# A change to a kernel

A Trainium2 kernel in raw Bass for eight cores. Each change is traced through the code before it is run; then its result is given, and at the end why.

## The inputs

From the reference program:

~~~python
D_MODEL = 1024
BATCH = 4
SEQ = 8192
DEPTH = 1
ATTN_HEADS = 8
HEAD_DIM = 64
ATTN_QK_WIDTH = ATTN_HEADS * 2 * HEAD_DIM
ATTN_V_WIDTH = ATTN_HEADS * 2 * HEAD_DIM
ATTN_WIDTH = ATTN_V_WIDTH
CONV_WIDTH = D_MODEL
CONV_K = 3
N_BRANCHES = 2
NUM_BUCKETS = 32
MAX_DISTANCE = 128
Q_BLOCK = 128
DEEPNORM_ALPHA = (2.0 * DEPTH) ** 0.25
DEEPNORM_BETA = (8.0 * DEPTH) ** -0.25
LN_EPS = 1e-5
RMS_EPS = 1e-5
NEG_INF = -1e30
IN_WIDTHS = [ATTN_QK_WIDTH, ATTN_QK_WIDTH, ATTN_V_WIDTH, ATTN_WIDTH,
             CONV_WIDTH, CONV_WIDTH, CONV_WIDTH, CONV_WIDTH]
IN_SPLITS = [int(s) for s in np.cumsum(IN_WIDTHS)[:-1]]
IN_TOTAL = int(sum(IN_WIDTHS))
kernel_name = "hybrid_diffattn_shortconv_gated_merge"
def setup_inputs(seed: int = 0) -> dict:
    key = jax.random.key(seed)
    ks = jax.random.split(key, 24)
    f32 = jnp.float32
    d = D_MODEL
    x = jax.random.normal(ks[0], (BATCH, SEQ, d), f32)
    c = jax.random.normal(ks[1], (BATCH, d), f32)
    w_ada = jax.random.normal(ks[2], (DEPTH, d, 3 * d), f32) * (d ** -0.5) * 0.1
    b_ada = jax.random.normal(ks[3], (DEPTH, 3 * d), f32) * 0.02
    col_scale = [1.0, 1.0, DEEPNORM_BETA, 1.0, 1.0, 1.0, DEEPNORM_BETA, 1.0]
    pieces = [jax.random.normal(kk, (DEPTH, d, wdt), f32) * (d ** -0.5) * sc
              for kk, wdt, sc in zip(jax.random.split(ks[4], len(IN_WIDTHS)), IN_WIDTHS, col_scale)]
    w_in = jnp.concatenate(pieces, axis=-1)
    lambda_q1 = jax.random.normal(ks[5], (DEPTH, HEAD_DIM), f32) * 0.1
    lambda_k1 = jax.random.normal(ks[6], (DEPTH, HEAD_DIM), f32) * 0.1
    lambda_q2 = jax.random.normal(ks[7], (DEPTH, HEAD_DIM), f32) * 0.1
    lambda_k2 = jax.random.normal(ks[8], (DEPTH, HEAD_DIM), f32) * 0.1
    subln_gain = 1.0 + 0.02 * jax.random.normal(ks[9], (DEPTH, 2 * HEAD_DIM), f32)
    rel_bias = jax.random.normal(ks[10], (NUM_BUCKETS, ATTN_HEADS), f32) * 0.3
    conv_w = jax.random.normal(ks[11], (DEPTH, CONV_K, CONV_WIDTH), f32) * (CONV_K ** -0.5)
    w_branch = jax.random.normal(ks[12], (DEPTH, N_BRANCHES, ATTN_WIDTH, d), f32) * (ATTN_WIDTH ** -0.5) * DEEPNORM_BETA
    w_gate = jax.random.normal(ks[13], (DEPTH, d, N_BRANCHES * d), f32) * (d ** -0.5)
    b_gate = jax.random.normal(ks[14], (DEPTH, N_BRANCHES * d), f32) * 0.1
    w_out = jax.random.normal(ks[15], (DEPTH, d, d), f32) * (d ** -0.5) * DEEPNORM_BETA
    ln_gain = 1.0 + 0.02 * jax.random.normal(ks[16], (DEPTH, d), f32)
    ln_bias = 0.02 * jax.random.normal(ks[17], (DEPTH, d), f32)
    return {"x": x, "c": c, "w_ada": w_ada, "b_ada": b_ada, "w_in": w_in,
            "lambda_q1": lambda_q1, "lambda_k1": lambda_k1, "lambda_q2": lambda_q2, "lambda_k2": lambda_k2,
            "subln_gain": subln_gain, "rel_bias": rel_bias, "conv_w": conv_w, "w_branch": w_branch,
            "w_gate": w_gate, "b_gate": b_gate, "w_out": w_out, "ln_gain": ln_gain, "ln_bias": ln_bias}
~~~

## The kernel

This version passes the check below. Parts that the changes do not touch are left out, as marked.

~~~python
import math
from contextlib import ExitStack
import numpy as np
import concourse.bass as bass
import concourse.mybir as mybir
from concourse.bass_utils import run_bass_kernel_spmd
F32 = mybir.dt.float32
BF16 = mybir.dt.bfloat16
ALU = mybir.AluOpType
AF = mybir.ActivationFunctionType
AX = mybir.AxisListType
D = 1024
S = 8192
NCORES = 8
LN_EPS = 1e-5
RMS_EPS = 1e-5
LAMBDA_INIT = 0.8 - 0.6 * math.exp(0.0)
ALPHA = 2.0 ** 0.25
NF = 512
class _Op:
    __slots__ = ("eng", "fn", "dma", "deps", "need", "sem", "val", "prev", "idx")
class Sched:
    NP = 12
    def __init__(self, nc, es):
        self.nc = nc
        self.es = es
        self.sem = {}
        self.cnt = {}
# ... lines 29 to 33 left out
        self.waited = {}
        self.ops = []
        self.n = 0
        self.fam = {}
        self.alias = {}
        self.touched = set()
    @staticmethod
    def family(k):
        return (k if isinstance(k, str) else k[0]).rstrip("0123456789")
    def add(self, eng, fn, reads=(), writes=(), dma=False):
        op = _Op()
        op.eng, op.fn, op.dma = eng, fn, dma
        op.need, op.sem, op.val, op.prev = False, None, None, 0
        op.idx = self.n
        self.n += 1
        cand = []
        wset = set(writes)
        for k in reads:
            if k in wset:
                continue
            w = self.lastw.get(k)
            if w is not None:
                cand.append(w)
        for k in wset:
            w = self.lastw.get(k)
            if w is not None:
                cand.append(w)
            cand.extend(self.readers.get(k, ()))
        for k in list(reads) + list(wset):
            if k in self.touched:
                continue
            self.touched.add(k)
            f = self.family(k)
            self.fam.setdefault(f, []).append(k)
            for g in self.alias.get(f, ()):
                for k2 in self.fam.get(g, ()):
                    w = self.lastw.get(k2)
                    if w is not None:
                        cand.append(w)
                    cand.extend(self.readers.get(k2, ()))
        latest = {}
        deps = []
        seen = set()
        for d in cand:
            if id(d) in seen:
                continue
            seen.add(id(d))
            if d.dma:
                deps.append(d)
                continue
            if d.eng == "pe" and eng == "pe" and not dma:
                continue
            cur = latest.get(d.eng)
            if cur is None or d.idx > cur.idx:
                latest[d.eng] = d
        for d in latest.values():
            d.need = True
            deps.append(d)
        op.deps = deps
        for k in wset:
            self.lastw[k] = op
            self.readers[k] = []
        for k in reads:
            if k not in wset:
                self.readers.setdefault(k, []).append(op)
        self.ops.append(op)
        return op
    def dma(self, eng, out, in_, reads=(), writes=()):
        return self.add(eng, lambda e: e.dma_start(out=out, in_=in_), reads, writes, dma=True)
    def _pool(self, q):
        if q not in self.dpool:
            self.dpool[q] = [self.es.enter_context(self.nc.semaphore(f"d_{q}_{i}")) for i in range(self.NP)]
            self.dval[q] = [0] * self.NP
            self.dcnt[q] = 0
        return self.dpool[q]
    def run(self):
        nc = self.nc
        ops, self.ops = self.ops, []
        for op in ops:
            if op.dma:
                pool = self._pool(op.eng)
                i = self.dcnt[op.eng]
                self.dcnt[op.eng] += 1
                slot = i % self.NP
                op.sem = pool[slot]
                op.prev = self.dval[op.eng][slot]
                self.dval[op.eng][slot] += 16
                op.val = self.dval[op.eng][slot]
            elif op.need:
                if op.eng not in self.sem:
                    self.sem[op.eng] = self.es.enter_context(nc.semaphore(f"s_{op.eng}"))
                    self.cnt[op.eng] = 0
                self.cnt[op.eng] += 1
                op.sem = self.sem[op.eng]
# ... lines 128 to 132 left out
        def mk(e):
            def body(eng):
                waited = sched.waited.setdefault(e, {})
                for op in by.get(e, ()):
                    w = {}
# ... lines 138 to 147 left out
                    for k, (sem, val) in w.items():
                        if waited.get(k, 0) < val:
                            eng.wait_ge(sem, val)
                            waited[k] = val
                    ins = op.fn(eng)
# ... lines 153 to 156 left out
                if e in sched.dpool:
                    for slot, sem in enumerate(sched.dpool[e]):
                        v = sched.dval[e][slot]
                        k = id(sem)
                        if v > 0 and waited.get(k, 0) < v:
                            eng.wait_ge(sem, v)
                            waited[k] = v
            return body
# ... lines 165 to 170 left out
class Mem:
    def __init__(self, nc, sc):
        self.nc, self.sc = nc, sc
        self.cur = 0
        self.dead = []
    class Scope:
        def __init__(self, mem):
            self.mem = mem
        def __enter__(self):
            self.es = ExitStack()
            self.base = self.mem.cur
            self.live = []
            return self
        def __exit__(self, *a):
            self.mem.dead += self.live
            self.mem.cur = self.base
            self.es.close()
        def __call__(self, name, shape, dt=F32):
# ... lines 189 to 200 left out
            return self.es.enter_context(m.nc.sbuf_tensor(name, list(shape), dt))
    def scope(self):
        return Mem.Scope(self)
def MM(out, lhsT, rhs, start=True, stop=True):
    return lambda e: e.matmul(out, lhsT, rhs, start=start, stop=stop)
def TR(out, in_, idn):
    return lambda e: e.transpose(out, in_, idn)
def ACTV(out, in_, func, bias=None, scale=None):
    kw = {}
    if bias is not None:
        kw["bias"] = bias
    if scale is not None:
        kw["scale"] = scale
    return lambda e: e.activation(out, in_, func, **kw)
def TT(out, in0, in1, op):
    return lambda e: e.tensor_tensor(out, in0, in1, op)
def TS(out, in0, s1, s2, op0, op1=None):
    if op1 is None:
        return lambda e: e.tensor_scalar(out, in0, s1, None, op0)
    return lambda e: e.tensor_scalar(out, in0, s1, s2, op0, op1)
def STT(out, in0, scalar, in1, op0, op1):
    return lambda e: e.scalar_tensor_tensor(out, in0, scalar, in1, op0, op1)
def CP(out, in_):
    return lambda e: e.tensor_copy(out, in_)
def MSET(out, v):
    return lambda e: e.memset(out, v)
def build_nc():
    nc = bass.Bass("TRN2", target_bir_lowering=False)
    def din(name, shape, dt=F32):
        return nc.dram_tensor(name, list(shape), dt, kind="ExternalInput").ap()
# ... lines 231 to 253 left out
    out = nc.dram_tensor("out", [4096, D], F32, kind="ExternalOutput").ap()
    skind = "Internal"
    kT_scr = nc.dram_tensor("kT_scr", [8, 128, S], BF16, kind=skind).ap()
    v_scr = nc.dram_tensor("v_scr", [8, 128, 64, 130], BF16, kind=skind).ap()
    qT_scr = nc.dram_tensor("qT_scr", [8, 128, 4096], BF16, kind=skind).ap()
    uT_scr = nc.dram_tensor("uT_scr", [8, 128, 8, 512], BF16, kind=skind).ap()
    o_scr = nc.dram_tensor("o_scr", [4096, D], BF16, kind=skind).ap()
    ya_scr = nc.dram_tensor("ya_scr", [8, 128, 8, 512], BF16, kind=skind).ap()
    yc_scr = nc.dram_tensor("yc_scr", [8, 128, 8, 512], BF16, kind=skind).ap()
    fp_scr_t = nc.dram_tensor("fp_scr", [8, NF], F32, kind=skind)
    fp_scr = fp_scr_t.ap()
    with ExitStack() as es:
        sc = Sched(nc, es)
        mem = Mem(nc, sc)
        PS = [es.enter_context(nc.psum_tensor(f"ps{i}", [128, 1024], F32)) for i in range(4)]
        PSB = [p.bitcast(BF16) for p in PS]
        def bk(i, h=None):
            if h is None:
                return [("ps", i, 0), ("ps", i, 1)]
            return [("ps", i, h)]
        def pv(b, n=512):
            return PS[b[0]][:, b[1] * 512: b[1] * 512 + n]
        psrot = [4]
        def next_bank():
            i = psrot[0] % 8
            psrot[0] += 1
            return (i // 2, i % 2)
        ev = [0]
        def evac(out_ap, in_ap, reads, writes, scale=None, bias=None):
            ev[0] += 1
            if ev[0] % 2 == 0:
                if scale is None:
                    sc.add("dve", CP(out_ap, in_ap), reads=reads, writes=writes)
                elif bias is None:
                    sc.add("dve", TS(out_ap, in_ap, scale, None, ALU.mult), reads=reads, writes=writes)
                else:
                    sc.add("dve", TS(out_ap, in_ap, scale, bias, ALU.mult, ALU.add), reads=reads, writes=writes)
            else:
                if scale is None:
                    sc.add("act", ACTV(out_ap, in_ap, AF.Copy), reads=reads, writes=writes)
                elif bias is None:
                    sc.add("act", ACTV(out_ap, in_ap, AF.Copy, scale=scale), reads=reads, writes=writes)
                else:
                    sc.add("act", ACTV(out_ap, in_ap, AF.Identity, bias=bias, scale=scale), reads=reads, writes=writes)
        def bn(out_ap, in_ap, reads, writes):
            sc.add("dve", lambda e: e.bn_stats(out_ap, in_ap), reads=reads, writes=writes)
        def bna(out_ap, in_ap, reads, writes):
            sc.add("dve", lambda e: e.bn_aggr(out_ap, in_ap), reads=reads, writes=writes)
        def wsrc(w, c0, n=256):
            return w[:, c0:c0 + n].rearrange("(k p) c -> p k c", p=128)
        sp_ = es.enter_context(mem.scope())
# ... lines 305 to 311 left out
        gain08 = sp_("gain08", [128, 128])
        uTh = sp_("uTh", [128, 8, 128], BF16)
        hmask = sp_("hmask", [128, 128])
        TPb = sp_("TPb", [128, 8, 4, 64], BF16)
# ... lines 316 to 318 left out
        QORD = [0, 11, 1, 10, 2, 9, 3, 15, 4, 14, 5, 13, 6, 12, 7, 8]
        UORD = [x_ for y_ in range(8) for x_ in (15 - y_, y_)]
        with mem.scope() as sba:
# ... lines 322 to 337 left out
            with mem.scope() as sb0:
# ... lines 339 to 351 left out
                def ld_x(t):
                    s = t % 2
                    sc.dma("sp", xt[s][:], x_kv[t * 512:(t + 1) * 512, :].rearrange("(a p) d -> p a d", p=128),
                           writes=[("xt", s)])
# ... lines 356 to 359 left out
                def ld_ada(k):
                    sc.dma("sp", ringf[k % 4], w_ada[k * 128:(k + 1) * 128, 0:2048], writes=ringk[k % 4])
# ... lines 362 to 365 left out
                def pump_wa(n):
                    for _ in range(n):
                        if wq_a:
                            dst_, key_, base_, c0_ = wq_a.pop(0)
                            s_ = ctr[0] % 2
                            ctr[0] += 1
                            sc.dma("sp", stg[s_][:], wsrc(w_in, base_ + c0_), writes=[("stgA", s_)])
                            if s_ == 0:
                                sc.add("act", ACTV(dst_[:, :, c0_:c0_ + 256], stg[s_][:], AF.Copy), reads=[("stgA", s_)],
                                       writes=[(key_, c0_ // 256)])
                            else:
                                sc.add("dve", CP(dst_[:, :, c0_:c0_ + 256], stg[s_][:]), reads=[("stgA", s_)],
                                       writes=[(key_, c0_ // 256)])
# ... lines 379 to 406 left out
                sc.add("act", ACTV(fps[:], PS[2][0:8, 0:NF], AF.Exp, bias=nrb[:, 0:1]), reads=["nrb"],
                       writes=bk(2, 0) + ["fps"])
                sc.dma("act", fp_scr, fps[:], reads=["fps"], writes=["fp_scr"])
                for hf in range(2):
                    for dl in range(2):
                        sc.dma("act", TPf[64 * hf:64 * hf + 64, :, dl, :],
                               bass.AP(fp_scr_t, hf * 256 + 128 * (1 - dl), [[1, 64], [NF, 8], [1, 64]]),
                               reads=["fp_scr"], writes=[("TPf", hf, dl)])
                def ln_stats(s):
                    for a in range(4):
                        for hh in range(2):
                            bn(stats[s][:, a, hh * 6:(hh + 1) * 6], xt[s][:, a, hh * 512:(hh + 1) * 512],
                               [("xt", s)], [("stats", s, a, hh)])
                        bna(mv[s][:, a, :], stats[s][:, a, :], [("stats", s, a, 0), ("stats", s, a, 1)], [("mv", s, a)])
                    sc.add("dve", TS(rstd[s][:], mv[s][:, :, 1], LN_EPS, None, ALU.add),
                           reads=[("mv", s, a) for a in range(4)], writes=[("rstd", s)])
                    sc.add("pool", TT(rstd[s][:], rstd[s][:], mhalf[:, 0:4], ALU.pow), reads=["mhalf"],
                           writes=[("rstd", s)])
                    for a in range(4):
                        sc.add("dve", TS(xn[s][:, a, :], xt[s][:, a, :], mv[s][:, a, 0:1], rstd[s][:, a:a + 1],
                                         ALU.subtract, ALU.mult),
                               reads=[("xt", s), ("mv", s, a), ("rstd", s)], writes=[("xn", s, a)])
                ln_stats(0)
                for k in range(8):
                    for cb in range(4):
                        sc.add("pe", MM(PS[cb // 2][:, (cb % 2) * 512:(cb % 2 + 1) * 512], crep[:, k, :],
                                        ringf[k % 4][:, cb * 512:(cb + 1) * 512], start=(k == 0), stop=(k == 7)),
                               reads=ringk[k % 4] + ["crep"], writes=bk(cb // 2, cb % 2))
                    if k < 4:
                        ld_ada(k + 4)
                    if k in (0, 1):
                        pump_wa(1)
                for i in range(2):
                    sc.add("dve", TT(prod[:], PS[i][:].rearrange("p (b x) -> p b x", b=8),
                                     bass.AP(ident_f, 0, [[128, 128], [0, 8], [1, 128]]), ALU.mult),
                           reads=["ident_f"], writes=bk(i) + ["prod"])
                    sc.add("dve", (lambda o_, i_: lambda e: e.reduce_sum(o_, i_, AX.X))(modc[:, 8 * i:8 * i + 8], prod[:]),
                           reads=["prod"], writes=[("modc", i)])
                    sc.add("dve", TT(modc[:, 8 * i:8 * i + 8], modc[:, 8 * i:8 * i + 8], bac[:, 8 * i:8 * i + 8], ALU.add),
                           reads=["bac"], writes=[("modc", i)])
                sc.add("dve", TS(scale1[:], modc[:, 8:16], 1.0, None, ALU.add), reads=[("modc", 1)], writes=["scale1"])
                mk_ = [("modc", 0), "scale1"]
                pump_wa(2)
                ld_x(1)
                sc.add("dve", MSET(TPb[:, :, 0, :], 0.0), writes=["TPb0"])
                sc.add("dve", MSET(TPb[:, :, 3, :], 1.0), writes=["TPb3"])
            qsb = sba("qsb", [128, 8, 512], BF16)
            vsb = [sba(f"vsb{i}", [128, 4, 8, 130], BF16) for i in range(2)]
            def ln_uT(s):
                for dmc in range(8):
                    b = next_bank()
                    for a in range(4):
                        sc.add("pe", TR(PSB[b[0]][:, b[1] * 1024 + a * 128: b[1] * 1024 + (a + 1) * 128],
                                        xn[s][:, a, dmc * 128:(dmc + 1) * 128], ident[:]),
                               reads=[("xn", s, a), "ident"], writes=bk(*b))
                    evac(uT[s][:, dmc, :], PSB[b[0]][:, b[1] * 1024: b[1] * 1024 + 512],
                         reads=mk_, writes=bk(*b) + [("uT", s, dmc)],
                         scale=scale1[:, dmc:dmc + 1], bias=modc[:, dmc:dmc + 1])
            KT, VT, QT = [None, None], [None, None], [None, None]
            def load_piece(h, pc):
                hs = h % 2
                sc.dma("sp", QT[hs][:, pc * 1024:(pc + 1) * 1024], qT_scr[h][:, pc * 1024:(pc + 1) * 1024],
                       reads=[("qT_scr", 2 * pc), ("qT_scr", 2 * pc + 1)], writes=[("QT", hs, pc)])
                sc.dma("sp", KT[hs][:, pc * 2048:(pc + 1) * 2048], kT_scr[h][:, pc * 2048:(pc + 1) * 2048],
                       reads=[("kT_scr", t) for t in range(4 * pc, 4 * pc + 4)], writes=[("KT", hs, pc)])
                sc.dma("sp", VT[hs][:, pc * 16:(pc + 1) * 16, :], v_scr[h][:, pc * 16:(pc + 1) * 16, :],
                       reads=[("v_scr", t, a) for t in range(4 * pc, 4 * pc + 4) for a in range(4)],
                       writes=[("VT", hs, pc)])
# ... lines 475 to 551 left out
            with mem.scope() as sbh:
# ... lines 553 to 556 left out
                for hh in range(2):
                    bn(sth[:, hh * 6:(hh + 1) * 6], xh[:, hh * 512:(hh + 1) * 512], ["xh"], [("sth", hh)])
                bna(mvh[:], sth[:], [("sth", 0), ("sth", 1)], ["mvh"])
                sc.add("dve", TS(rsh[:], mvh[:, 1:2], LN_EPS, None, ALU.add), reads=["mvh"], writes=["rsh"])
                sc.add("pool", TT(rsh[:], rsh[:], mhalf[:, 0:1], ALU.pow), reads=["mhalf"], writes=["rsh"])
                a_tile(12)
                sc.add("dve", TS(xhn[:], xh[:], mvh[:, 0:1], rsh[:, 0:1], ALU.subtract, ALU.mult),
                       reads=["xh", "mvh", "rsh"], writes=["xhn"])
                a_tile(13)
                for dmc in range(8):
                    b = next_bank()
                    sc.add("pe", TR(PSB[b[0]][:, b[1] * 1024: b[1] * 1024 + 128], xhn[:, dmc * 128:(dmc + 1) * 128],
                                    ident[:]),
                           reads=["xhn", "ident"], writes=bk(*b))
                    evac(uTh[:, dmc, :], PSB[b[0]][:, b[1] * 1024: b[1] * 1024 + 128], reads=mk_,
                         writes=bk(*b) + [("uTh", dmc)], scale=scale1[:, dmc:dmc + 1], bias=modc[:, dmc:dmc + 1])
                a_tile(14)
            a_last = a_tile
        s1 = es.enter_context(mem.scope())
        wX = s1("wX", [128, 32768], BF16)
        wXv = wX[:].rearrange("p (k c) -> p k c", k=8)
        uTc = [s1(f"uTc{i}", [128, 8, 512], BF16) for i in range(2)]
        stgW = s1("stgW", [128, 8, 256])
        with mem.scope() as sbb:
            KT[0] = sbb("KT0", [128, S], BF16)
            VT[0] = sbb("VT0", [128, 64, 130], BF16)
            QT[0] = sbb("QT0", [128, 4096], BF16)
            NPB = 7
            PB = [sbb(f"PB{i}", [128, 2, 2, 256], BF16) for i in range(NPB)]
            for fam_, old_ in (("KT", ("xt",)), ("VT", ("xt", "stgA")), ("QT", ("stgA",))):
                assert sc.alias[fam_] == set(old_), (fam_, sc.alias[fam_])
            for pc in range(3):
                load_piece(0, pc)
            a_last(15)
            load_piece(0, 3)
            QT[1] = sbb("QT1", [128, 4096], BF16)
            KT[1] = sbb("KT1", [128, S], BF16)
            VT[1] = sbb("VT1", [128, 64, 130], BF16)
            NE = 4
            RL = [sbb(f"RL{i}", [128, 2, 2]) for i in range(NE)]
            NR = [sbb(f"NR{i}", [128, 2]) for i in range(NE)]
            T2 = [sbb(f"TX{i}", [128, 2, 128]) for i in range(NE)]
            XO = [sbb(f"XO{i}", [128, 2, 128]) for i in range(NE)]
            BS = [sbb(f"BS{i}", [128, 2, 6]) for i in range(NE)]
            MV = [sbb(f"MV{i}", [128, 2, 2]) for i in range(NE)]
            MQ = [sbb(f"MQ{i}", [128, 2]) for i in range(NE)]
            ON = [sbb(f"ON{i}", [128, 2, 128], BF16) for i in range(NE)]
            LAG = 2
            units = []
            post = {}
            strip = 0
            for h in range(8):
                for jj in (QORD if h == 0 else UORD):
                    for u in range(2 * jj + 2):
                        units.append((h, jj, u, strip))
                    last = len(units) - 1
                    for n_, nm in ((2, "x"), (3, "b"), (4, "o")):
                        post.setdefault(last + LAG + n_ - 1, []).append((nm, h, jj, strip))
                    strip += 1
            NU = len(units)
            def stage1(n):
                h, jj, u, st = units[n]
                s = n % 2
                hs = h % 2
                c0 = 128 if u == 2 * jj + 1 else 0
                qs = slice(jj * 256 + c0, (jj + 1) * 256)
                for a in range(2):
                    kb = 2 * u + a
                    for m in range(2):
                        rows = slice(64 * m, 64 * m + 64)
                        sc.add("pe", MM(PS[s][:, m * 512 + a * 256 + c0:m * 512 + a * 256 + 256],
                                        KT[hs][rows, kb * 128:(kb + 1) * 128], QT[hs][rows, qs]),
                               reads=[("KT", hs, kb // 16), ("QT", hs, jj // 4)], writes=bk(s, m))
            def stage2(n):
                h, jj, u, st = units[n]
                s = n % 2
                if jj == 14 and u == 4 and h + 1 < 8:
                    for pc in range(4):
                        load_piece(h + 1, pc)
                p = n % NPB
                pk = [("PB", p)]
                c0 = 128 if u == 2 * jj + 1 else 0
                src = PS[s][:].rearrange("p (m a x) -> p m a x", m=2, a=2)
                dst = PB[p][:].rearrange("p a m x -> p m a x")
                sc.add("act", ACTV(dst[:, :, :, c0:256], src[:, :, :, c0:256], AF.Exp), reads=[], writes=bk(s) + pk)
                tk = ["TPb", "TPb0", "TPb3"]
                if u == 2 * jj - 1:
                    tab = bass.AP(TPb, h * 256 + 128, [[2048, 128], [0, 2], [1, 64]])
                    o_ = PB[p][:, 1, :, 0:64]
                    sc.add("dve", TT(o_, o_, tab, ALU.mult), reads=tk, writes=pk)
                elif u >= 2 * jj:
                    w = 192 if u == 2 * jj else 128
                    tab = bass.AP(TPb, h * 256 + 64, [[2048, 128], [-64, 2], [0, 2], [1, w]])
                    o_ = PB[p][:, :, :, c0:c0 + w]
                    sc.add("dve", TT(o_, o_, tab, ALU.mult), reads=tk, writes=pk)
            def pvmm(n):
                h, jj, u, st = units[n]
                hs, p, e = h % 2, n % NPB, 2 + st % 2
                for c in range(2):
                    if c == 0 and u == 2 * jj + 1:
                        continue
                    for m in range(2):
                        for a in range(2):
                            kb = 2 * u + a
                            sc.add("pe", MM(PS[e][:, c * 512 + m * 129:c * 512 + m * 129 + 129],
                                            PB[p][:, a, m, c * 128:(c + 1) * 128], VT[hs][:, kb, 0:129],
                                            start=(kb == 0 and m == 0), stop=(m == 1 and kb == 4 * jj + 1 + 2 * c)),
                                   reads=[("PB", p), ("VT", hs, kb // 16)], writes=bk(e, c))
            def finish(nm, h, jj, st):
                e = st % NE
                pe_ = 2 + st % 2
                acc = [[PS[pe_][:, c * 512 + m * 129:c * 512 + m * 129 + 129] for m in range(2)] for c in range(2)]
                if nm == "x":
                    dens = bass.AP(PS[pe_], 128, [[1024, 128], [512, 2], [129, 2]])
                    sc.add("dve", (lambda o_, i_: lambda en: en.reciprocal(o_, i_))(RL[e][:], dens),
                           reads=[], writes=bk(pe_) + [("RL", e)])
                    sc.add("dve", TS(NR[e][:], RL[e][:, :, 1], neglam[:, 0:1], None, ALU.mult),
                           reads=[("RL", e), "neglam"], writes=[("NR", e)])
                    for c in range(2):
                        sc.add("dve", TS(T2[e][:, c, :], acc[c][1][:, 0:128], NR[e][:, c:c + 1], None, ALU.mult),
                               reads=[("NR", e)], writes=bk(pe_, c) + [("TX", e, c)])
                        sc.add("dve", STT(XO[e][:, c, :], acc[c][0][:, 0:128], RL[e][:, c, 0:1], T2[e][:, c, :],
                                          ALU.mult, ALU.add),
                               reads=[("RL", e), ("TX", e, c)], writes=bk(pe_, c) + [("XO", e, c)])
                elif nm == "b":
                    for c in range(2):
                        bn(BS[e][:, c, :], XO[e][:, c, :], [("XO", e, c)], [("BS", e, c)])
                        bna(MV[e][:, c, :], BS[e][:, c, :], [("BS", e, c)], [("MV", e, c)])
                    sc.add("dve", STT(MQ[e][:], MV[e][:, :, 0], 1.0, MV[e][:, :, 0], ALU.mult, ALU.mult),
                           reads=[("MV", e, 0), ("MV", e, 1)], writes=[("MQ", e)])
                    sc.add("dve", STT(MQ[e][:], MQ[e][:], RMS_EPS, MV[e][:, :, 1], ALU.add, ALU.add),
                           reads=[("MV", e, 0), ("MV", e, 1)], writes=[("MQ", e)])
                    sc.add("pool", TT(MQ[e][:], MQ[e][:], mhalf[:, 0:2], ALU.pow), reads=["mhalf"], writes=[("MQ", e)])
                elif nm == "o":
                    for c in range(2):
                        sc.add("dve", STT(ON[e][:, c, :], XO[e][:, c, :], MQ[e][:, c:c + 1], gain08[:], ALU.mult, ALU.mult),
                               reads=[("XO", e, c), ("MQ", e), "gain08"], writes=[("ON", e, c)])
                    sc.dma("sp", o_scr[jj * 256:(jj + 1) * 256, h * 128:(h + 1) * 128].rearrange("(c p) d -> p c d", c=2),
                           ON[e][:], reads=[("ON", e, 0), ("ON", e, 1)], writes=[("o_scr", jj // 2, h, jj % 2)])
            xq = list(range(16))
            def x_cast(i):
                sc.add("dve", CP(wXv[:, :, i * 256:(i + 1) * 256], stgW[:]), reads=["stgW"], writes=[("wX", i)])
            def x_load(i):
                sc.dma("sp", stgW[:], wsrc(w_in, 4096 + i * 256), writes=["stgW"])
            def ld_u(j):
                sc.dma("sp", uTc[j % 2][:], uT_scr[j], reads=[("uT_scr", j)], writes=[("uTc", j % 2)])
            stage1(0)
            stage1(1)
            for n in range(NU + LAG + 12):
                if n < NU:
                    stage2(n)
                if 0 <= n - LAG < NU:
                    pvmm(n - LAG)
                if n + 2 < NU:
                    stage1(n + 2)
                for f_ in post.get(n, []):
                    finish(*f_)
                if n >= 200 and (n - 200) % 100 == 0 and (n - 200) // 100 <= 16:
                    i = (n - 200) // 100
                    if i > 0:
                        x_cast(i - 1)
                    if i < 16:
                        x_load(i)
                if n in (1900, 1950):
                    ld_u((n - 1900) // 50)
        s2 = es.enter_context(mem.scope())
        wza = s2("wza", [128, 8, 1024], BF16)
        W1 = s2("Wa", [128, 8, 4, 512], BF16)
        oT = s2("oT", [128, 4, D], BF16)
        psrot[0] = 0
        def mm8(b, w3, wkey, rhs_list, rkeys, n=512):
            for k in range(8):
                sc.add("pe", MM(pv(b, n), w3(k), rhs_list[k], start=(k == 0), stop=(k == 7)),
                       reads=rkeys + [wkey], writes=bk(*b))
        def wxc(c0):
            return (lambda k: wXv[:, k, c0:c0 + 128]), ("wX", c0 // 256)
        y_blocks = [(wza[:, :, i * 256:(i + 1) * 256], ("wza", i), w_in, 3072 + i * 256) for i in range(4)]
        srcs = [(w_gate, 0), (w_gate, 1024), (w_branch[0], 0), (w_branch[1], 0)]
        for i in range(2):
            for ty in range(4):
                y_blocks.append((W1[:, :, ty, i * 256:(i + 1) * 256], ("Wa", ty, i), srcs[ty][0], srcs[ty][1] + i * 256))
        def ld_o(j):
            sc.dma("sp", oT[:], o_scr[j * 512:(j + 1) * 512, :].rearrange("(a p) c -> p a c", p=128),
                   reads=[("o_scr", j, h, o) for h in range(8) for o in range(2)], writes=["oT"])
# ... lines 741 to 750 left out
            def halo(cb):
                b1 = next_bank()
                mm8(b1, *wxc(1024 + cb * 128), hl, hk, n=128)
                b2 = next_bank()
                mm8(b2, *wxc(2048 + cb * 128), hl, hk, n=128)
                sc.add("dve", TT(vh[:, cb, :], pv(b1, 128), hmask[:], ALU.mult), reads=["hmask"],
                       writes=bk(*b1) + [("vh", cb)])
                sc.add("dve", TT(vh[:, cb, :], pv(b2, 128), vh[:, cb, :], ALU.mult), reads=[],
                       writes=bk(*b2) + [("vh", cb)])
# ... lines 760 to 838 left out
            def z_load():
                if nld[0] < len(z_blocks):
                    q = nld[0]
                    nld[0] += 1
                    sc.dma("sp", stgs[q % 3], wsrc(z_blocks[q][2], z_blocks[q][3]), writes=[stgk[q % 3]])
# ... lines 844 to 856 left out
            def ld_c(j):
                sc.dma("sp", yc[:], yc_scr[j], reads=[("yc_scr", j)], writes=["ycy"])
# ... lines 859 to 944 left out
def _bucket(n):
    if n < 16:
        return n
    v = np.log(np.float32(n) / np.float32(16.0)) / np.float32(math.log(128 / 16)) * np.float32(16.0)
    return min(16 + int(np.float32(v)), 31)
# ... lines 950 to 988 left out
    for core in range(NCORES):
# ... lines 990 to 1011 left out
def out_rows(core):
    return np.arange(S).reshape(64, 2, 64)[:, core % 2].reshape(-1)
_NC_CACHE = {}
def kernel(**inputs):
    if "nc" not in _NC_CACHE:
        _NC_CACHE["nc"] = build_nc()
    nc = _NC_CACHE["nc"]
    maps = make_in_maps(inputs)
    res = run_bass_kernel_spmd(nc, maps, core_ids=list(range(NCORES)))
    outp = np.empty((4, S, D), np.float32)
    for core in range(NCORES):
        b, half = core // 2, core % 2
        o = np.asarray(res.results[core]["out"]).reshape(64, 64, D)
        outp[b].reshape(64, 2, 64, D)[:, half] = o
    return outp
~~~

## The check

Each version is built for the chip and then run in the instruction-level simulator with its race detector on. The run must end, and the outputs must be finite and agree with the reference within bounds. A version can fail by a data race, a semaphore race, a deadlock, NaN or inf, wrong values, a read of memory that it has not written, or a refusal by the build. The simulator fills memory that was never written with NaN and refuses most reads of bytes that still belong to an earlier tile.

## Change 1, to the kernel above

~~~diff
--- before.py
+++ after.py
@@ -40,7 +40,7 @@
     @staticmethod
     def family(k):
         return (k if isinstance(k, str) else k[0]).rstrip("0123456789")
-    def add(self, eng, fn, reads=(), writes=(), dma=False):
+    def add(self, eng, fn, reads=(), writes=(), dma=False, behind=None):
         op = _Op()
         op.eng, op.fn, op.dma = eng, fn, dma
         op.need, op.sem, op.val, op.prev = False, None, None, 0
@@ -89,6 +89,9 @@
         for d in latest.values():
             d.need = True
             deps.append(d)
+        if behind is not None:
+            behind.need = True
+            deps.append(behind)
         op.deps = deps
         for k in wset:
             self.lastw[k] = op
@@ -265,8 +268,10 @@
     with ExitStack() as es:
         sc = Sched(nc, es)
         mem = Mem(nc, sc)
-        PS = [es.enter_context(nc.psum_tensor(f"ps{i}", [128, 1024], F32)) for i in range(4)]
-        PSB = [p.bitcast(BF16) for p in PS]
+        PSA = es.enter_context(nc.psum_tensor("ps", [128, 4096], F32))
+        PSAB = PSA.bitcast(BF16)
+        PS = [PSA[:, i * 1024:(i + 1) * 1024] for i in range(4)]
+        PSB = [PSAB[:, i * 2048:(i + 1) * 2048] for i in range(4)]
         def bk(i, h=None):
             if h is None:
                 return [("ps", i, 0), ("ps", i, 1)]
@@ -437,7 +442,7 @@
                     if k in (0, 1):
                         pump_wa(1)
                 for i in range(2):
-                    sc.add("dve", TT(prod[:], PS[i][:].rearrange("p (b x) -> p b x", b=8),
+                    sc.add("dve", TT(prod[:], PS[i].rearrange("p (b x) -> p b x", b=8),
                                      bass.AP(ident_f, 0, [[128, 128], [0, 8], [1, 128]]), ALU.mult),
                            reads=["ident_f"], writes=bk(i) + ["prod"])
                     sc.add("dve", (lambda o_, i_: lambda e: e.reduce_sum(o_, i_, AX.X))(modc[:, 8 * i:8 * i + 8], prod[:]),
@@ -581,8 +586,8 @@
             KT[0] = sbb("KT0", [128, S], BF16)
             VT[0] = sbb("VT0", [128, 64, 130], BF16)
             QT[0] = sbb("QT0", [128, 4096], BF16)
-            NPB = 7
-            PB = [sbb(f"PB{i}", [128, 2, 2, 256], BF16) for i in range(NPB)]
+            NPB = 5
+            PB = [sbb(f"PB{i}", [128, 4, 448], BF16) for i in range(NPB)]
             for fam_, old_ in (("KT", ("xt",)), ("VT", ("xt", "stgA")), ("QT", ("stgA",))):
                 assert sc.alias[fam_] == set(old_), (fam_, sc.alias[fam_])
             for pc in range(3):
@@ -592,95 +597,131 @@
             QT[1] = sbb("QT1", [128, 4096], BF16)
             KT[1] = sbb("KT1", [128, S], BF16)
             VT[1] = sbb("VT1", [128, 64, 130], BF16)
-            NE = 4
+            NE = 3
             RL = [sbb(f"RL{i}", [128, 2, 2]) for i in range(NE)]
             NR = [sbb(f"NR{i}", [128, 2]) for i in range(NE)]
-            T2 = [sbb(f"TX{i}", [128, 2, 128]) for i in range(NE)]
-            XO = [sbb(f"XO{i}", [128, 2, 128]) for i in range(NE)]
+            AC = [sbb(f"AC{i}", [128, 2, 258]) for i in range(NE)]
             BS = [sbb(f"BS{i}", [128, 2, 6]) for i in range(NE)]
             MV = [sbb(f"MV{i}", [128, 2, 2]) for i in range(NE)]
             MQ = [sbb(f"MQ{i}", [128, 2]) for i in range(NE)]
             ON = [sbb(f"ON{i}", [128, 2, 128], BF16) for i in range(NE)]
             LAG = 2
+            for i in range(NPB):
+                sc.add("pool", MSET(PB[i][:, :, 0:64], 0.0), writes=[("PB", i)])
+            POS3 = {(0, 0): 0, (1, 0): 256, (0, 1): 512, (1, 1): 768, (2, 0): 1024, (2, 1): 1280}
+            ORD3 = [(2, 0), (0, 1), (0, 0), (1, 1), (1, 0), (2, 1)]
+            POSD = {(3, 0): 0, (0, 0): 64, (1, 0): 320, (2, 0): 512, (1, 1): 640, (2, 1): 832, (3, 1): 960, (0, 1): 1024}
+            ORDD = [(2, 0), (0, 1), (0, 0), (1, 1), (1, 0), (2, 1), (3, 0), (3, 1)]
             units = []
             post = {}
             strip = 0
             for h in range(8):
                 for jj in (QORD if h == 0 else UORD):
-                    for u in range(2 * jj + 2):
-                        units.append((h, jj, u, strip))
+                    nb = 4 * jj
+                    sizes = [3] * (nb // 3) if nb % 3 == 0 else (
+                        [3] * (nb // 3) + [2] if nb % 3 == 2 else [3] * (nb // 3 - 1) + [2, 2])
+                    k0 = 0
+                    for u, sz_ in enumerate(sizes):
+                        units.append((h, jj, u, strip, k0, sz_))
+                        k0 += sz_
+                    units.append((h, jj, len(sizes), strip, k0, 4))
                     last = len(units) - 1
-                    for n_, nm in ((2, "x"), (3, "b"), (4, "o")):
-                        post.setdefault(last + LAG + n_ - 1, []).append((nm, h, jj, strip))
+                    for n_, nm in ((0, "a"), (1, "x"), (2, "b"), (3, "o")):
+                        post.setdefault(last + LAG + n_, []).append((nm, h, jj, strip))
                     strip += 1
             NU = len(units)
+            def piece(jj, k0, nb, i, m):
+                x0 = 64 * i if nb == 4 else 0
+                return (POSD if nb == 4 else POS3)[i, m], x0, 256 - x0
+            RUN = {2: 256, 3: 384, 4: 320}
+            def col(nb, pos):
+                return 448 * (pos // RUN[nb]) + 64 + pos % RUN[nb]
             def stage1(n):
-                h, jj, u, st = units[n]
+                h, jj, u, st, k0, nb = units[n]
                 s = n % 2
                 hs = h % 2
-                c0 = 128 if u == 2 * jj + 1 else 0
-                qs = slice(jj * 256 + c0, (jj + 1) * 256)
-                for a in range(2):
-                    kb = 2 * u + a
-                    for m in range(2):
-                        rows = slice(64 * m, 64 * m + 64)
-                        sc.add("pe", MM(PS[s][:, m * 512 + a * 256 + c0:m * 512 + a * 256 + 256],
-                                        KT[hs][rows, kb * 128:(kb + 1) * 128], QT[hs][rows, qs]),
-                               reads=[("KT", hs, kb // 16), ("QT", hs, jj // 4)], writes=bk(s, m))
+                held = None
+                for i, m in (ORDD if nb == 4 else [o_ for o_ in ORD3 if o_[0] < nb]):
+                    kb = k0 + i
+                    pos, x0, w = piece(jj, k0, nb, i, m)
+                    rows = slice(64 * m, 64 * m + 64)
+                    bnk = 3 * s + pos // 512
+                    op_ = sc.add("pe", MM(PSA[:, 1536 * s + pos:1536 * s + pos + w],
+                                          KT[hs][rows, kb * 128:(kb + 1) * 128],
+                                          QT[hs][rows, jj * 256 + x0:(jj + 1) * 256]),
+                                 reads=[("KT", hs, kb // 16), ("QT", hs, jj // 4)], writes=bk(bnk // 2, bnk % 2),
+                                 behind=held if (i, m) == ((1, 1) if nb == 4 else (2, 1)) else None)
+                    if (i, m) == (2, 0):
+                        held = op_
             def stage2(n):
-                h, jj, u, st = units[n]
+                h, jj, u, st, k0, nb = units[n]
                 s = n % 2
-                if jj == 14 and u == 4 and h + 1 < 8:
+                if jj == 14 and u == 3 and h + 1 < 8:
                     for pc in range(4):
                         load_piece(h + 1, pc)
                 p = n % NPB
                 pk = [("PB", p)]
-                c0 = 128 if u == 2 * jj + 1 else 0
-                src = PS[s][:].rearrange("p (m a x) -> p m a x", m=2, a=2)
-                dst = PB[p][:].rearrange("p a m x -> p m a x")
-                sc.add("act", ACTV(dst[:, :, :, c0:256], src[:, :, :, c0:256], AF.Exp), reads=[], writes=bk(s) + pk)
+                w = {2: 1024, 3: 1536, 4: 1280}[nb]
+                bw = [k_ for b_ in range(3 * s, 3 * s + (w + 511) // 512) for k_ in bk(b_ // 2, b_ % 2)]
+                sc.add("act", ACTV(PB[p][:, :, 64:64 + w // 4],
+                                    PSA[:, 1536 * s:1536 * s + w].rearrange("p (g x) -> p g x", g=4), AF.Exp), reads=[], writes=bw + pk)
                 tk = ["TPb", "TPb0", "TPb3"]
-                if u == 2 * jj - 1:
+                if nb < 4 and k0 + nb == 4 * jj:
+                    c0_, c1_ = (col(nb, POS3[nb - 1, m]) for m in range(2))
                     tab = bass.AP(TPb, h * 256 + 128, [[2048, 128], [0, 2], [1, 64]])
-                    o_ = PB[p][:, 1, :, 0:64]
+                    o_ = bass.AP(PB[p], c0_, [[1792, 128], [c1_ - c0_, 2], [1, 64]])
                     sc.add("dve", TT(o_, o_, tab, ALU.mult), reads=tk, writes=pk)
-                elif u >= 2 * jj:
-                    w = 192 if u == 2 * jj else 128
-                    tab = bass.AP(TPb, h * 256 + 64, [[2048, 128], [-64, 2], [0, 2], [1, w]])
-                    o_ = PB[p][:, :, :, c0:c0 + w]
+                elif nb == 4:
+                    tab = bass.AP(TPb, h * 256 + 64, [[2048, 128], [0, 2], [1, 128]])
+                    o_ = bass.AP(PB[p], 128, [[1792, 128], [1344, 2], [1, 128]])
+                    sc.add("dve", TT(o_, o_, tab, ALU.mult), reads=tk, writes=pk)
+                    tab = bass.AP(TPb, h * 256 + 64, [[2048, 128], [0, 2], [0, 2], [1, 128]])
+                    o_ = bass.AP(PB[p], 512, [[1792, 128], [448, 2], [192, 2], [1, 128]])
+                    sc.add("dve", TT(o_, o_, tab, ALU.mult), reads=tk, writes=pk)
+                    tab = bass.AP(TPb, h * 256 + 64, [[2048, 128], [0, 2], [1, 64]])
+                    o_ = bass.AP(PB[p], 64, [[1792, 128], [1344, 2], [1, 64]])
                     sc.add("dve", TT(o_, o_, tab, ALU.mult), reads=tk, writes=pk)
             def pvmm(n):
-                h, jj, u, st = units[n]
-                hs, p, e = h % 2, n % NPB, 2 + st % 2
+                h, jj, u, st, k0, nb = units[n]
+                hs, p = h % 2, n % NPB
                 for c in range(2):
-                    if c == 0 and u == 2 * jj + 1:
-                        continue
-                    for m in range(2):
-                        for a in range(2):
-                            kb = 2 * u + a
-                            sc.add("pe", MM(PS[e][:, c * 512 + m * 129:c * 512 + m * 129 + 129],
-                                            PB[p][:, a, m, c * 128:(c + 1) * 128], VT[hs][:, kb, 0:129],
+                    for i in range(nb):
+                        if nb == 4 and c == 0 and i > 1:
+                            continue
+                        kb = k0 + i
+                        for m in range(2):
+                            pos, x0, w = piece(jj, k0, nb, i, m)
+                            if nb == 4:
+                                q0 = col(nb, pos) + c * 128 - x0
+                            else:
+                                q0 = col(nb, pos + c * 128)
+                            lhs = bass.AP(PB[p], q0, [[1792, 128], [1, 128]])
+                            sc.add("pe", MM(PS[3][:, c * 512 + m * 129:c * 512 + m * 129 + 129], lhs, VT[hs][:, kb, 0:129],
                                             start=(kb == 0 and m == 0), stop=(m == 1 and kb == 4 * jj + 1 + 2 * c)),
-                                   reads=[("PB", p), ("VT", hs, kb // 16)], writes=bk(e, c))
+                                   reads=[("PB", p), ("VT", hs, kb // 16)], writes=bk(3, c))
             def finish(nm, h, jj, st):
                 e = st % NE
-                pe_ = 2 + st % 2
-                acc = [[PS[pe_][:, c * 512 + m * 129:c * 512 + m * 129 + 129] for m in range(2)] for c in range(2)]
-                if nm == "x":
-                    dens = bass.AP(PS[pe_], 128, [[1024, 128], [512, 2], [129, 2]])
+                if nm == "a":
+                    for c in range(2):
+                        sc.add("dve", CP(AC[e][:, c, :], PS[3][:, c * 512:c * 512 + 258]), reads=[],
+                               writes=bk(3, c) + [("AC", e, c)])
+                elif nm == "x":
+                    dens = bass.AP(AC[e], 128, [[516, 128], [258, 2], [129, 2]])
                     sc.add("dve", (lambda o_, i_: lambda en: en.reciprocal(o_, i_))(RL[e][:], dens),
-                           reads=[], writes=bk(pe_) + [("RL", e)])
+                           reads=[("AC", e, 0), ("AC", e, 1)], writes=[("RL", e)])
                     sc.add("dve", TS(NR[e][:], RL[e][:, :, 1], neglam[:, 0:1], None, ALU.mult),
                            reads=[("RL", e), "neglam"], writes=[("NR", e)])
                     for c in range(2):
-                        sc.add("dve", TS(T2[e][:, c, :], acc[c][1][:, 0:128], NR[e][:, c:c + 1], None, ALU.mult),
-                               reads=[("NR", e)], writes=bk(pe_, c) + [("TX", e, c)])
-                        sc.add("dve", STT(XO[e][:, c, :], acc[c][0][:, 0:128], RL[e][:, c, 0:1], T2[e][:, c, :],
+                        sc.add("dve", TS(AC[e][:, c, 129:257], AC[e][:, c, 129:257], NR[e][:, c:c + 1], None, ALU.mult),
+                               reads=[("NR", e)], writes=[("AC", e, c)])
+                    for c in range(2):
+                        sc.add("dve", STT(AC[e][:, c, 0:128], AC[e][:, c, 0:128], RL[e][:, c, 0:1], AC[e][:, c, 129:257],
                                           ALU.mult, ALU.add),
-                               reads=[("RL", e), ("TX", e, c)], writes=bk(pe_, c) + [("XO", e, c)])
+                               reads=[("RL", e)], writes=[("AC", e, c)])
                 elif nm == "b":
                     for c in range(2):
-                        bn(BS[e][:, c, :], XO[e][:, c, :], [("XO", e, c)], [("BS", e, c)])
+                        bn(BS[e][:, c, :], AC[e][:, c, 0:128], [("AC", e, c)], [("BS", e, c)])
+                    for c in range(2):
                         bna(MV[e][:, c, :], BS[e][:, c, :], [("BS", e, c)], [("MV", e, c)])
                     sc.add("dve", STT(MQ[e][:], MV[e][:, :, 0], 1.0, MV[e][:, :, 0], ALU.mult, ALU.mult),
                            reads=[("MV", e, 0), ("MV", e, 1)], writes=[("MQ", e)])
@@ -689,8 +730,8 @@
                     sc.add("pool", TT(MQ[e][:], MQ[e][:], mhalf[:, 0:2], ALU.pow), reads=["mhalf"], writes=[("MQ", e)])
                 elif nm == "o":
                     for c in range(2):
-                        sc.add("dve", STT(ON[e][:, c, :], XO[e][:, c, :], MQ[e][:, c:c + 1], gain08[:], ALU.mult, ALU.mult),
-                               reads=[("XO", e, c), ("MQ", e), "gain08"], writes=[("ON", e, c)])
+                        sc.add("dve", STT(ON[e][:, c, :], AC[e][:, c, 0:128], MQ[e][:, c:c + 1], gain08[:], ALU.mult, ALU.mult),
+                               reads=[("AC", e, c), ("MQ", e), "gain08"], writes=[("ON", e, c)])
                     sc.dma("sp", o_scr[jj * 256:(jj + 1) * 256, h * 128:(h + 1) * 128].rearrange("(c p) d -> p c d", c=2),
                            ON[e][:], reads=[("ON", e, 0), ("ON", e, 1)], writes=[("o_scr", jj // 2, h, jj % 2)])
             xq = list(range(16))
@@ -711,14 +752,14 @@
                     stage1(n + 2)
                 for f_ in post.get(n, []):
                     finish(*f_)
-                if n >= 200 and (n - 200) % 100 == 0 and (n - 200) // 100 <= 16:
-                    i = (n - 200) // 100
+                if n >= 140 and (n - 140) % 66 == 0 and (n - 140) // 66 <= 16:
+                    i = (n - 140) // 66
                     if i > 0:
                         x_cast(i - 1)
                     if i < 16:
                         x_load(i)
-                if n in (1900, 1950):
-                    ld_u((n - 1900) // 50)
+                if n in (1270, 1303):
+                    ld_u((n - 1270) // 33)
         s2 = es.enter_context(mem.scope())
         wza = s2("wza", [128, 8, 1024], BF16)
         W1 = s2("Wa", [128, 8, 4, 512], BF16)
~~~

### Trace

1. The hunks, in order.
- `add` gains `behind`, an extra dependency with `need = True`.
- PSUM becomes one `[128, 4096]` tensor `PSA`; `PS[i]` and `PSB[i]` are slices of 1024 fp32 and 2048 bf16.
- The `prod` read drops `[:]`.
- `PB`: 5 tiles of `[128, 4, 448]` bf16.
- `NE = 3`; `AC` `[128, 2, 258]` replaces `TX` and `XO`; Pool zeroes `PB[:, :, 0:64]`; units hold 2, 3 or 4 key blocks; a new step "a".
- `stage1` writes banks `3s..3s+2`; `stage2` has one Exp over up to three banks and new mask patterns.
- `pvmm` always accumulates in `PS[3]`, banks 6 and 7; `finish` works from `AC`.
- The `x_load`, `x_cast` and `ld_u` trips move.

2. Unit counts. `jj=0` gives `sizes=[]`; `jj=1` gives `[2,2]`; `jj=2` gives `[3,3,2]`; `jj=15` gives twenty 3s. Each list sums to `4*jj`, so the diagonal unit has `k0 = 4*jj`. One head has 165 + 16 = 181 units, so `NU = 1448`. The last cast is at 140 + 16·66 = 1196 and `ld_u` is at 1270 and 1303, all inside the loop. `jj == 14` has 20 units, so `u == 3` fires once a head.

3. Does Exp read PSUM that was not written? With `nb=3`, six pieces of 256 cover 0..1536. With `nb=2`, positions 512, 0, 768, 256 cover 0..1024, and `w = 1024`. For the diagonal, widths are `256 - 64*i`: (3,0) 0..64, (0,0) 64..320, (1,0) 320..512, (2,0) 512..640, (1,1) 640..832, (2,1) 832..960, (3,1) 960..1024, (0,1) 1024..1280. That is a full cover of `w = 1280`, and no piece crosses a multiple of 512. Every matmul has `start=True`, which clears bits and leaves data.

4. Can two row tiles write one bank together? The Trainium skill, "PSUM — Partial Sum Buffer", says different row tiles must not use one bank at the same time and that software has to order them. `m=0` uses rows 0..63 and `m=1` rows 64..127.
- `nb=3`: the first bank holds only `m=0`, the second only `m=1`, the third (2,0) and (2,1). (2,0) is first in `ORD3` and sets `held`; (2,1) carries `behind=held`.
- Diagonal: the middle bank holds (2,0), (1,1), (2,1), (3,1). (1,1) is the first `m=1` write there and carries `behind=held`; (2,1) and (3,1) are issued after that wait.
- `nb=2`: no bank is mixed, and `behind` is never set.

`behind` is appended after the pe-to-pe skip, so the dependency is kept. The lines of `body` that turn `deps` into waits are left out. The wait is on an earlier PE instruction, so it forms no cycle.

5. Score bank reuse. `bw` lists banks `3s` up to `3s + ceil(w/512) - 1` as writes, matching `bnk = 3*s + pos//512`. `stage1(n+2)` is added after `stage2(n)`, so the first matmul into each bank finds the Exp as last writer and waits. Banks 0..5 do not meet banks 6 and 7.

6. `PB` columns. The row pitch is 4·448 = 1792, as in the access patterns. `w//4` is 256, 384 or 320, equal to `RUN`, and 64 + 384 = 448 fits. Diagonal starts from `col`: (3,0) 64, (0,0) 128, (1,0) 512, (2,0) 704, (1,1) 960, (2,1) 1152, (3,1) 1408, (0,1) 1472. Each piece lies within one run of 320.

7. The `lhs` reads, `q0 = col + c*128 - x0`.
- (0,0): 128 and 256, both written.
- (1,0): `c=0` reads 448..576, the zero pad then queries 64..127; `c=1` reads 576..704.
- (1,1): `c=0` starts at 896, also a pad.
- (2,m): `c=1` starts at 704 and 1152.
- (3,m): `c=1` starts at 0 and 1344, the pad then queries 192..255.

The pads are written by `MSET(PB[i][:, :, 0:64], 0.0)` under key `("PB", i)`. The Exp waits on that key, and nothing later writes columns 0..63 of a row. For `nb<4`, `pos + c*128` is a multiple of 128, as is `RUN`, so no read straddles a run.

8. Do the masks match the old ones? The old code gave block 0 table slots 1, 2 and ones from query 0; block 1 zero, 1, 2; block 2 slots 1, 2 from query 128; block 3 zero, then slot 1 at query 192. The new first op covers 128 and 128 + 1344 = 1472, width 128. The second covers 512, 704, 960, 1152. The third covers 64 and 1408, width 64. All start at table offset `h*256 + 64`, and the zero slot is now the pad. For the block before the diagonal, `nb=3` gives 1216 and 1536 and `nb=2` gives 512 and 1408, with slot 2 on queries 0..63 as before.

9. One accumulator for all strips: is it overwritten before it is copied? "a" runs at `n = last + LAG`, after `pvmm(last)` in that trip. The next strip's first `pvmm` is one trip later. The copy declares `bk(3, c)` as a write, so it waits for PE and the next `start` waits for it. At `kb == 0`, `m=0` clears the bank's bits and `m=1` overwrites columns 129..257 with clear bits. Later blocks add. `stop` falls on the last matmul of each bank: `i=1` for `c=0`, `i=3` for `c=1`. The copy reads 258 columns, all written.

10. Rings. "o" of a strip runs at `last+5`. The strip three later has its "a" at `last+5` at the earliest, and it is appended to `post` after "o", so the tracked read of `("AC", e, c)` comes first. `PB[p]` is read two trips after its write and reused after five. `dens` at 128 and 257, pitch 516, matches `AC`. The in-place DVE ops chain through the `AC` key, and only pe-to-pe dependencies are skipped.

11. Space and aliasing. `PB` grows by 17920 − 14336 = 3584 bytes. `TX` and `XO` free 8192, `AC` takes 6192 and `ON` frees 512, about 1 KB net. The total cannot be formed, since persistent tiles are left out. The memsets are added after `a_last(15)`, so the first-touch alias rule sees that tile's readers; `__call__`, which fills `alias`, is left out. The memset is SBUF only, legal on Pool. Uses of `PS` in omitted lines are left out too.

12. Weighing. No step reached a fault. The riskiest new access is the pair of row tiles sharing the third or middle score bank, closed by `behind=held`. Next is the pad read in `pvmm`, closed by the Pool memset. The remaining doubt is the extra kilobyte of SBUF and the omitted uses of `PS`. The version is expected to pass.

Verdict before the run: it passes the check (chance of passing: 82 in 100).

### Result

The version passed the check. It also gave the right result on a Trainium2 chip.

## Why change 1 passed

A near version failed with a data race:

~~~text
PsumBankConflict: PSUM bank conflict (core 0): PE WRITE(ps) and the earlier PE WRITE(ps) both use PSUM bank 1, partitions 0-31, and nothing orders them: the earlier instruction is PE instruction #3116 and engine PE is only synchronized with PE instructions through #3091. PSUM collision: two Tensor Engine matmuls from different row tiles (stationary operands at SBUF partitions 0 and 64, tiling mode 64x128) write the same PSUM bank quadrant (partitions 0-127 and 0-127) without ordering. The PE array runs different row tiles of one tiling mode concurrently; on trn2 this is NRT error 1004 (PSUM_COLLISION) at 4 or more fp32 columns per matmul and silently wrong sums at 1-2 columns.
[cut]
~~~

From that version to this one:

~~~diff
--- before.py
+++ after.py
@@ -41,5 +41,5 @@
     def family(k):
         return (k if isinstance(k, str) else k[0]).rstrip("0123456789")
-    def add(self, eng, fn, reads=(), writes=(), dma=False):
+    def add(self, eng, fn, reads=(), writes=(), dma=False, behind=None):
         op = _Op()
         op.eng, op.fn, op.dma = eng, fn, dma
@@ -90,4 +90,7 @@
             d.need = True
             deps.append(d)
+        if behind is not None:
+            behind.need = True
+            deps.append(behind)
         op.deps = deps
         for k in wset:
@@ -607,5 +610,5 @@
                 sc.add("pool", MSET(PB[i][:, :, 0:64], 0.0), writes=[("PB", i)])
             POS3 = {(0, 0): 0, (1, 0): 256, (0, 1): 512, (1, 1): 768, (2, 0): 1024, (2, 1): 1280}
-            ORD3 = [(0, 0), (0, 1), (1, 0), (2, 1), (2, 0), (1, 1)]
+            ORD3 = [(2, 0), (0, 1), (0, 0), (1, 1), (1, 0), (2, 1)]
             POSD = {(3, 0): 0, (0, 0): 64, (1, 0): 320, (2, 0): 512, (1, 1): 640, (2, 1): 832, (3, 1): 960, (0, 1): 1024}
             ORDD = [(2, 0), (0, 1), (0, 0), (1, 1), (1, 0), (2, 1), (3, 0), (3, 1)]
@@ -638,4 +641,5 @@
                 s = n % 2
                 hs = h % 2
+                held = None
                 for i, m in (ORDD if nb == 4 else [o_ for o_ in ORD3 if o_[0] < nb]):
                     kb = k0 + i
@@ -643,8 +647,11 @@
                     rows = slice(64 * m, 64 * m + 64)
                     bnk = 3 * s + pos // 512
-                    sc.add("pe", MM(PSA[:, 1536 * s + pos:1536 * s + pos + w],
-                                    KT[hs][rows, kb * 128:(kb + 1) * 128],
-                                    QT[hs][rows, jj * 256 + x0:(jj + 1) * 256]),
-                           reads=[("KT", hs, kb // 16), ("QT", hs, jj // 4)], writes=bk(bnk // 2, bnk % 2))
+                    op_ = sc.add("pe", MM(PSA[:, 1536 * s + pos:1536 * s + pos + w],
+                                          KT[hs][rows, kb * 128:(kb + 1) * 128],
+                                          QT[hs][rows, jj * 256 + x0:(jj + 1) * 256]),
+                                 reads=[("KT", hs, kb // 16), ("QT", hs, jj // 4)], writes=bk(bnk // 2, bnk % 2),
+                                 behind=held if (i, m) == ((1, 1) if nb == 4 else (2, 1)) else None)
+                    if (i, m) == (2, 0):
+                        held = op_
             def stage2(n):
                 h, jj, u, st, k0, nb = units[n]
~~~

The change packs score pieces of both row tiles into one PSUM bank. `rows = slice(64 * m, 64 * m + 64)` puts `m=0` at partition 0 and `m=1` at partition 64. In `POSD`, (2,0) at 512 shares the middle bank with (1,1) at 640, (2,1) at 832 and (3,1) at 960. In `POS3`, (2,0) at 1024 and (2,1) at 1280 share the third.

The Trainium skill, "PSUM — Partial Sum Buffer", states the rule: different row tiles must not use one bank at the same time, and software has to order them. The message agrees. `add` drops ordinary PE-to-PE dependencies at `if d.eng == "pe" and eng == "pe" and not dma`. The earlier kernel needed none, since `writes=bk(s, m)` gave each row tile its own bank.

`behind=held` closes the gap. It is appended after that skip, so the first `m=1` matmul into the mixed bank waits for (2,0) to complete. The reordered `ORD3` puts (2,0) first, so `held` is set.

The near version had no `behind`. Its message names bank 1 and operands at partitions 0 and 64. `QORD` starts at 0, so the first unit is diagonal with `s = 0`, and 512 // 512 gives bank 1. The pair is likely (2,0) and (1,1).

The trace in hindsight. Step 4 decided it: it listed the mixed banks for each unit size, found `behind=held` on the first `m=1` write, and saw that it is appended after the PE-to-PE skip. Step 4 rested on the left-out lines of `body` for turning `deps` into waits. Step 11 rested on the left-out `__call__` for aliasing and could not form the space total. The pass settles the two doubts of step 12: the extra bytes per partition fit (about 1 KB net), and the omitted uses of `PS` work on slices.

To carry over. When a change repacks the outputs of 64-row matmuls in PSUM, list for each bank which row tiles write it. Where two of one tiling mode write the same bank quadrant, find between them a PE wait that implies the earlier matmul is complete, or an explicit drain; the scheduler's PE-to-PE skip adds none.
